# A change to a kernel

A Trainium2 kernel in raw Bass. Each change is traced through the code before it is run; then its result is given, and at the end why.

## The inputs

From the reference program:

~~~python
D_MODEL = 1024
BATCH = 1
SEQ = 512
DEPTH = 1
N_META = 16
BLOCK = 128
WINDOW = 128
HEAD_DIM = 64
A_HEADS = D_MODEL // 256
A_V_DIM = 2 * HEAD_DIM
A_WIDTH = A_HEADS * A_V_DIM
B_HEADS = D_MODEL // 128
B_KV_HEADS = max(1, B_HEADS // 4)
B_GROUP = B_HEADS // B_KV_HEADS
B_WIDTH = B_HEADS * HEAD_DIM
D_FF = -(-8 * D_MODEL // (3 * 256)) * 256
EPS = 1e-6
QA_W = A_HEADS * 2 * HEAD_DIM
KA_W = A_HEADS * 2 * HEAD_DIM
VA_W = A_WIDTH
QB_W = B_WIDTH
KB_W = B_KV_HEADS * HEAD_DIM
VB_W = B_KV_HEADS * HEAD_DIM
GATE_W = D_MODEL
PROJ_W = QA_W + KA_W + VA_W + QB_W + KB_W + VB_W + 2 * GATE_W
DEPTH_2 = 2
N_A_LAYERS = (DEPTH_2 + 1) // 2
N_C_LAYERS = DEPTH_2 // 2
D_FF_2 = 4 * D_MODEL
NEG = -1e30
CONV_WIDTH = D_MODEL // 2
CONV_GROUPS = 8
CONV_K = 3
MLA_HEADS = 8
MLA_NOPE = 64
MLA_ROPE = 32
MLA_V = 64
MLA_KV_RANK = 256
MLA_Q_RANK = 3 * MLA_KV_RANK
ROPE_THETA = 10000.0
MLA_Q_BLOCK = 128
A_IN = 3 * CONV_WIDTH + MLA_Q_RANK + MLA_KV_RANK + MLA_ROPE
NSA_HEADS = 16
def setup_inputs(seed=0):
    out = dict(first_inputs(seed))
    for name, value in second_inputs(seed + 1).items():
        if name != "x":
            out[name + "_2"] = value
    return out
def setup_inputs(seed=0):
    import zlib
    import numpy as np
    out = dict(_drawn_inputs(seed))
    spreads = {}
    factors = {'subln_gain': 3.862,
     'sink_logits': 8.0,
     'a_q_norm_2': 8.0,
     'a_kv_norm_2': 4.289,
     'c_cmp_pe_k_2': 8.0}
    for name, (base, spread) in spreads.items():
        noise = np.random.default_rng([zlib.crc32(name.encode()), seed]).standard_normal(out[name].shape)
        drawn = base * np.exp(spread * noise) if base else spread * noise
        out[name] = __import__('jax').numpy.asarray(drawn.astype(out[name].dtype))
    for name, factor in factors.items():
        out[name] = (out[name] * factor).astype(out[name].dtype)
    return out
~~~

## The kernel

This version passes the check below. Parts that the changes do not touch are left out, as marked.

~~~python
from contextlib import ExitStack
import numpy as np
import concourse.bass as bass
from concourse import mybir
from concourse.alu_op_type import AluOpType as ALU
ACT = mybir.ActivationFunctionType
AX = mybir.AxisListType
F32 = mybir.dt.float32
F16 = mybir.dt.float16
BF16 = mybir.dt.bfloat16
P = 128
T = 512
NQ = T // P
M = 16
TM = T + M
D = 1024
KD = D // P
HD = 64
FF1 = 2816
KFF1 = FF1 // P
FF2 = 4096
KFF2 = FF2 // P
EPS = 1e-6
WS = 64.0
NEG = -1e30
NCMP = 31
NCP = 32
CL = 32
LINIT = 0.2
MLA_SCALE = 96.0 ** -0.5
TPU = 8
# ... lines 32 to 40 stand in the diff
    def tile(self, j, k):
        if self.name in LEADS and j < LEAD:
            return self.tau0 + k * LEAD + j
        return self.tau0 + (j * self.k + k if self.kind == "T" else k * self.width)
class Plan:
    def __init__(self):
        self.st, self.order = {}, []
        self.o = self.tau = self.ms = 0
        self.out_ms, self.unit_ms, self.out_tau, self.marks = [], {}, [], set()
        for name, kind, n, k, width in STAGES:
# ... lines 51 to 63 left out
            else:
                for t in range(n):
                    for kk in range(k):
                        tau = self.tau + kk * width
                        last = kk == k - 1
# ... lines 69 to 75 left out
                        if ends:
                            self.unit_ms[tau // TPU] = self.ms
# ... lines 78 to 83 stand in the diff
            self.r[name] = at
# ... lines 85 to 95 left out
    def step(self, tau, width, last):
# ... lines 97 to 104 left out
        if ends:
# ... lines 106 to 127 stand in the diff
           ("mb", 8), ("p2", 8), ("mc", 8), ("p3", 8), ("md", 8)]
NORM = {n: i for i, (n, _) in enumerate(SQUARES)}
PL = Plan()
# ... lines 131 to 143 left out
        self.kind, self.j, self.half, self.b = kind, j, half, b
# ... lines 145 to 147 left out
        self.last = half == 1 and b == kind.branches - 1
        self.extra = kind.extra and self.last
        self.c, self.u, self.lse, self.y = c, u, lse, y
        self.n_units = len(self.keys) + self.extra
# ... lines 152 to 197 left out
RUNS = make_runs()
# ... lines 199 to 212 left out
def head_rows(half):
    return slice(half * HD, (half + 1) * HD)
def aux_part(half):
    return head_rows(1 - half)
def group_of(j, half):
    return 2 * (j // 4) + half
# ... lines 219 to 240 left out
    half = 16
# ... lines 242 to 251 left out
        for half in range(2):
# ... lines 253 to 268 left out
        for half in range(2):
# ... lines 270 to 279 left out
        for kb in range(NQ):
# ... lines 281 to 286 left out
    for kb in range(NQ):
# ... lines 288 to 314 left out
def build_program(nc, x_in, stream, consts, params, aux, out):
    ctx = ExitStack()
    with ctx:
        def sb(name, shape, dt=F32):
            return ctx.enter_context(nc.sbuf_tensor(name, shape, dt))
        def sem(name):
            return ctx.enter_context(nc.semaphore(name))
# ... lines 322 to 327 left out
        xa = [xx[:, :, 0, :], xx[:, :, 1, :]]
        sq = sb("sq", [P, 2, TM])
        acc = sb("acc", [P, TM])
        rs = sb("rs", [P, TM])
# ... lines 332 to 351 left out
        cst = sb("cst", [P, 2])
# ... lines 353 to 392 left out
        q1w, at = view(at, [8, T], F16)
        q2w, at = view(at, [8, T], F16)
# ... lines 395 to 402 left out
        ya_, yb_ = ([a[:, :, x, :] for x in range(2)] for a in (ya4, yb4))
# ... lines 404 to 408 left out
        mx, at = pair(at, [KD, T])
        vzm = xx[:, :, :, :].rearrange("p a b c -> p (a b c)").bitcast(F32)[:, 0:NQ * 12 * HD].rearrange(
            "p (a b c) -> p a b c", a=NQ, b=4)
        cqs, at = pair(at, [6, T])
        cks, at = pair(at, [2, T])
        qr, at = view(at, [3, T])
# ... lines 415 to 425 left out
        k1h, at = view(at, [2, 4, T], F16)
# ... lines 427 to 437 left out
        hid = [hid16[:, (1 + n) * P:(2 + n) * P].rearrange("p (a b) -> p a b", a=2) for n in range(2)]
# ... lines 439 to 478 left out
                q = {"diff": q2d, "win": q2w, "nsa": q2h}[t.kind.name][:, t.tile, :]
# ... lines 480 to 485 left out
        pS = ctx.enter_context(nc.psum_tensor("pS", [P, 4, 512], F32))
        pT = ctx.enter_context(nc.psum_tensor("pT", [P, 2, 512], F32))
        pO = ctx.enter_context(nc.psum_tensor("pO", [P, 2, 512], F32))
# ... lines 489 to 498 left out
        evicted = sem("evicted")
# ... lines 500 to 550 left out
        S = PL.st
# ... lines 552 to 557 stand in the diff
            return pT[:, 0, :] if c % 2 else pS[:, 3, :]
# ... lines 559 to 610 left out
        def _(pe):
            unit = [-1]
            def weights(tau, n=1):
# ... lines 614 to 616 left out
                    unit[0] = u
# ... lines 618 to 629 stand in the diff
                    tau = s.tile(j, k)
                    wh, wl = weights(tau)
                    ah, al = rhs(0, k), rhs(1, k)
                    f, l = k == 0, k == s.k - 1
                    if meta is not None:
                        mps, mr = meta
                        pe.matmul(mps, wh, mr(0, k), start=f, stop=False)
                        pe.matmul(mps, wh, mr(1, k), start=False, stop=False)
                        pe.matmul(mps, wl, mr(0, k), start=False, stop=l)
                    pe.matmul(ps, wh, ah, start=f, stop=False)
                    pe.matmul(ps, wh, al, start=False, stop=False)
                    mm = pe.matmul(ps, wl, ah, start=False, stop=l)
                    if (tau, 0) in PL.marks:
                        mm.then_inc(mm_done, 1)
            def out_N(s, lhs, meta=None):
# ... lines 645 to 651 stand in the diff
                        wh, wl = weights(tau, s.width)
                        f, l = k == 0, k == s.k - 1
                        if meta is not None and t == 0:
                            pe.matmul(meta, lhs(0, k)[:, T:TM], wh, start=f, stop=False)
                            pe.matmul(meta, lhs(0, k)[:, T:TM], wl, start=False, stop=False)
                            pe.matmul(meta, lhs(1, k)[:, T:TM], wh, start=False, stop=l)
                        pe.matmul(ps, lhs(0, k)[:, a], wh, start=f, stop=False)
                        pe.matmul(ps, lhs(0, k)[:, a], wl, start=False, stop=False)
# ... lines 660 to 670 stand in the diff
                        if k == 0:
# ... lines 672 to 684 stand in the diff
                    pe.matmul(pO[0:M, 1, 4:5], acc[:, T:TM], ones[:, 0:1], start=True, stop=True)
                for t in range(NQ):
                    mm = pe.matmul(pO[:, 1, t:t + 1], acc[:, t * P:(t + 1) * P], ones[:, 0:1], start=True, stop=True)
                mm.then_inc(norm_mm, 1)
            def norm_spread(name, meta=False):
# ... lines 690 to 692 left out
                pe.matmul(pT[:, 1, :], ones[:, :], diag[:, 0:T], start=True, stop=True).then_inc(norm_wide, 1)
# ... lines 694 to 780 left out
                    e = (t.tile + (8 if t.kind.name == "win" else 0)) // 2 - 1
# ... lines 782 to 790 left out
            def attention(run):
                for kind, n, c in run.pre:
                    extra_scores(kind, n, c)
                for s in range(-run.ahead, run.n):
                    t, nxt = run.at(s), run.at(s + run.ahead)
                    if t is not None and (t.b == 0):
                        pe.wait_ge(lse_rows, t.lse + 1)
                    e = run.ended(s - 2)
                    if e is not None and e.kind.name == "diff":
                        sum_squares(e.j)
                    for i in range(run.steps(s)):
                        if t is not None and i < t.n_units:
                            key_scores(t, i)
                        if i == 1 and run.turned(s):
                            turn_lse(run.turned(s))
                        if nxt is not None and i < len(nxt.nat):
                            nat_scores(nxt, i)
                        if t is not None and i < t.n_units and t.u + i >= run.u0 + 2:
# ... lines 809 to 828 stand in the diff
            pe.wait_ge(rhs_ready, PL.r["kb"] + 1)
# ... lines 830 to 832 left out
            for n in range(KD):
                out_T(S[f"mrg_ga{n}"], 0, xr)
                out_T(S[f"mrg_gb{n}"], 0, xr)
                if n == 0:
                    pe.wait_ge(rhs_ready, PL.r["mrg"])
                out_T(S[f"mrg_a{n}"], 0, of(ya_))
# ... lines 839 to 852 stand in the diff
            out_T(S["kr"], 0, xr)
            norm_sum("ckv")
            out_T(S["cq"], 0, xr)
            norm_spread("ckv")
            def rope(n, o):
                pe.wait_ge(evicted, o + 1)
                if n == 2:
                    pe.wait_ge(rope_done, 1)
                pe.matmul(rope_bank(n), swap[:, :], qr[:, (2, 0, 1)[n], :], start=True, stop=True).then_inc(rope_mm, 1)
# ... lines 862 to 866 left out
            for j in range(2):
                out_T(S["kn"], j, of(cks))
            norm_sum("cq")
# ... lines 870 to 882 stand in the diff
            pe.wait_ge(evicted, S["qn"].o0 + NQ)
            attention(RUNS["mla"])
            pe.wait_ge(rhs_ready, PL.r["p1"])
            for j in range(KD):
# ... lines 887 to 908 stand in the diff
                    rh, rl = (z[q][:, 2 * c:2 * c + 2, k:k + 16 * (NCMP - 1) + 1:16] for q in range(2))
# ... lines 910 to 917 left out
                    if (tau, 0) in PL.marks:
# ... lines 919 to 926 stand in the diff
            bank_free(s.o0)
# ... lines 928 to 934 stand in the diff
                mm = pe.matmul(ps, hh, wl, start=False, stop=True)
# ... lines 936 to 942 stand in the diff
# ... lines 943 to 945 left out
            mlp(1, "p3", "h1", "md")
# ... lines 947 to 955 stand in the diff
                        act.wait_ge(mm_done, PL.unit_ms[u - WR])
                    act.activation(w_hi[:, u % WR, :], w_raw[:, u % RAW, :], ACT.Copy, scale=WS).then_inc(hi_split, 1)
                    n_hi[0] += 1
            def out_of(s, j=0):
                split_hi(PL.out_tau[s.o0 + j], most=splits(s, j))
            def hi(r, dst, a, scale=1.0):
                act.activation(dst, a, ACT.Identity, scale=scale).then_inc(rhs_hi, 1)
            def hi_parts(name, dst):
                for n, (a, j) in enumerate(dst):
                    out_of(S[name], n)
                    act.wait_ge(evicted, S[name].o0 + n + 1)
# ... lines 967 to 978 left out
            def head_parts(name, j, dst):
                out_of(S[name], j)
                act.wait_ge(evicted, S[name].o0 + j + 1)
                for half in range(2):
                    rows = head_rows(half)
                    ins = act.activation(dst(half)[rows], src[rows, j % 2, :], ACT.Identity)
                ins.then_inc(rhs_hi, 1)
# ... lines 986 to 1011 left out
                act.wait_ge(lse_in, t.tile + 1 + (8 if t.kind.name == "win" else 0))
# ... lines 1013 to 1015 left out
                    act.wait_ge(lse_sum, t.tile + 1 + (8 if t.kind.name == "win" else 0))
# ... lines 1017 to 1019 left out
                    if t.kind.name == "nsa" and t.tile == 0:
# ... lines 1021 to 1028 left out
            def y_hi(t, dst):
                act.wait_ge(unit_av, t.u + t.n_units)
                hi(PL.r[t.kind.rhs] + t.j, dst[0][:, t.j, :], y_bank(t.y))
            def y_square(t):
                act.wait_ge(unit_av, t.u + t.n_units)
# ... lines 1034 to 1042 left out
                act.activation(sq[:, 1, 0:T], sq[:, 1, 0:T], ACT.Exp, scale=-0.5).then_inc(y_rstd, 1)
# ... lines 1044 to 1051 stand in the diff
                        act.wait_ge(sink_in, 1)
                        act.activation(sink_m[:, :, :], sink_m[:, :, :], ACT.Exp).then_inc(sink_exp, 1)
                pending = None
                for s in range(-run.ahead, run.n):
                    t, nxt = run.at(s), run.at(s + run.ahead)
                    for i in range(run.steps(s)):
                        if t is not None and i < t.n_units:
                            key_exp(t, i)
                        if pending is not None:
                            nat_exp(pending)
                            pending = None
                        if nxt is not None and i < len(nxt.nat):
                            pending = nxt.c + i
                        e = run.ended(s - 2)
                        if i == 0 and e is not None and e.kind.name == "diff":
                            y_power(e)
                        if i == 0 and run.summed(s):
                            log_sums(run.summed(s))
                        if i == 1 and run.joined(s):
                            exp_joined(run.joined(s))
                        e = run.ended(s - 1)
                        if i == 2 and e is not None and e.kind.name == "diff":
                            y_square(e)
                        e = run.ended(s - 3)
                        if i == 0 and e is not None and e.kind.name == "diff":
                            y_scaled_hi(e, dst["diff"])
# ... lines 1078 to 1083 stand in the diff
            for k in range(KD):
                square(k, X[:, k, :], TM)
# ... lines 1086 to 1091 stand in the diff
            act.activation(lam[:, 0:2], lam[:, 0:2], ACT.Exp).then_inc(act_out, 1)
# ... lines 1093 to 1108 stand in the diff
                    out_of(s)
                    act.wait_ge(evicted, s.o0 + 1)
# ... lines 1111 to 1113 left out
                act.wait_ge(computed, PL.s["mrg"] + n + 1)
                hi(PL.r["mrg"] + n, mg[0][:, n, :], src[:, n % 2, :], 0.5 / WS)
            for n in range(KD):
                out_of(S["wo"], n)
                act.wait_ge(evicted, S["wo"].o0 + n + 1)
# ... lines 1119 to 1121 left out
            for n in range(KFF1):
                out_of(S["ffgu"], 2 * n)
                act.wait_ge(evicted, S["ffgu"].o0 + 2 * n + 1)
# ... lines 1125 to 1143 left out
            for name, n_, dst in (("ckv", 2, cks), ("cq", 6, cqs)):
                for n in range(n_):
                    out_of(S[name], n)
                    act.wait_ge(evicted, S[name].o0 + n + 1)
# ... lines 1148 to 1155 left out
            for j in range(2):
                head_parts("kn", j, lambda half: km[:, 0, 2 * j + half, :])
# ... lines 1158 to 1167 stand in the diff
                hi(PL.r["qr"] + j, qrp[0][:, j, :], qr[:, j, :])
# ... lines 1169 to 1175 stand in the diff
                    act.wait_ge(evicted, s.o0 + n + 1)
# ... lines 1177 to 1194 left out
            for j in range(4):
                out_of(S["kvc"], j)
                act.wait_ge(evicted, S["kvc"].o0 + j + 1)
                hi(PL.r["z"] + j, z[0][:, j, :], src[:, j % 2, :])
# ... lines 1199 to 1204 stand in the diff
                act.activation(tmp[:, 2, 0:2 * NCMP], tmp[:, 2, 0:2 * NCMP], ACT.Tanh,
                               scale=0.7978845608028654).then_inc(act_out, 1)
                act.wait_ge(computed, PL.s["hid"] + c + 1)
# ... lines 1208 to 1215 stand in the diff
            out_of(S["cv2"], 0)
# ... lines 1217 to 1219 left out
            act.wait_ge(gate_in, 1)
# ... lines 1221 to 1233 stand in the diff
                split_lo(PL.out_tau[s.o0 + j], look=0)
                dve.wait_ge(mm_done, PL.out_ms[s.o0 + j])
            def link(ins):
                chain[0] += 1
                return ins.then_inc(dve_chain, 1)
            def sync():
# ... lines 1240 to 1246 stand in the diff
                                             in1=w_hi[:, u % WR, :], op0=ALU.mult, op1=ALU.subtract).then_inc(lo_split, 1)
                    n_lo[0] += 1
            def out_of(s, j=0):
# ... lines 1250 to 1256 stand in the diff
                dve.scalar_tensor_tensor(out=dst, in0=a, scalar=scale, in1=h, op0=ALU.mult,
# ... lines 1258 to 1266 left out
            def norm_rstd(name, n=D, meta=False, to=None):
# ... lines 1268 to 1270 left out
                dve.tensor_scalar(rt[:, 0, 0:NQ], pO[:, 1, 0:NQ], 1.0 / n, EPS, ALU.mult, ALU.add).then_inc(mean_ready, 1)
# ... lines 1272 to 1281 left out
            def norm_done(name):
                dve.wait_ge(rs_ready, NORM[name] + 1)
                sync()
# ... lines 1285 to 1290 left out
            def evict_scaled(s, j, dst, f, r=rs):
                ps = out_of(s, j)
                dve.scalar_tensor_tensor(out=dst, in0=ps, scalar=f, in1=r[:, 0:T], op0=ALU.mult,
                                         op1=ALU.mult).then_inc(evicted, 1)
# ... lines 1295 to 1334 left out
            def head_parts(name, n, hi_, lo_, again=None, f=1.0, r=rs):
                s, r0 = S[name], PL.r[name]
                for j in range(n + 1):
                    if j < n:
                        ps = out_of(s, j)
                        if last_lo[0]:
                            dve.wait_ge(rhs_ready, last_lo[0])
                        dve.scalar_tensor_tensor(out=src[:, j % 2, :], in0=ps, scalar=f, in1=r[:, 0:T], op0=ALU.mult,
                                                 op1=ALU.mult).then_inc(evicted, 1)
                    if j:
                        moved(s, j - 1)
                        head_lo(r0 + j - 1, lambda half: hi_(j - 1, half), lambda half: lo_(j - 1, half),
                                again and (lambda half: again(j - 1, half)), j - 1)
            def key_parts(name, b):
                head_parts(name, 2, lambda j, half: k1h[:, b, group_of(4 * j, half), :],
                           lambda j, half: k2h[head_rows(half), b, group_of(4 * j, half), :],
                           lambda j, half: k1h[aux_part(half), b, group_of(4 * j, half), :])
# ... lines 1352 to 1467 left out
            def y_to_mean(t):
                dve.wait_ge(y_summed, t.j + 1)
                dve.tensor_scalar(sq[:, 0, 0:T], pT[:, 1, :], 1.0 / P, EPS, ALU.mult, ALU.add).then_inc(y_mean, 1)
# ... lines 1471 to 1476 left out
            def y_scale(t):
# ... lines 1478 to 1481 left out
                dve.scalar_tensor_tensor(out=r1, in0=y_bank(t.y), scalar=lam[:, 3:4], in1=r0, op0=ALU.mult,
# ... lines 1483 to 1490 stand in the diff
                    extra_sum(kind, qi, n, c)
# ... lines 1492 to 1496 left out
                for s in range(-run.ahead, run.n):
                    t, nxt = run.at(s), run.at(s + run.ahead)
                    for i in range(run.steps(s)):
# ... lines 1500 to 1520 left out
                        if i == 0 and e is not None and e.kind.name == "diff":
                            y_scaled_lo(e, dst["diff"])
# ... lines 1523 to 1528 stand in the diff
            dve.wait_ge(par_loaded, 16)
            dve.wait_ge(x_loaded, 16)
            for k in range(KD):
                add_square("x0", k, TM)
# ... lines 1533 to 1538 stand in the diff
            norm("x0", meta=True, to=rn)
# ... lines 1540 to 1559 left out
            link(dve.tensor_tensor(lam[:, 2:3], lam[:, 1:2], lam[:, 0:1], ALU.subtract))
# ... lines 1561 to 1572 stand in the diff
                    meta_keys(km1d, km2d, 2 * h + half, half, mt[:, h * M:(h + 1) * M])
# ... lines 1574 to 1578 left out
            for t in range(NQ):
# ... lines 1580 to 1587 stand in the diff
            sync()
# ... lines 1589 to 1596 left out
            for t in range(NQ):
                ps = out_of(S["vb"], t).rearrange("p (a d) -> p a d", d=HD)[:, 0:2, :]
# ... lines 1599 to 1605 stand in the diff
                for c, name in enumerate(("a", "b")):
# ... lines 1607 to 1609 left out
                    dve.scalar_tensor_tensor(out=tmp[:, 2 + c, :], in0=tmp[:, c, :], scalar=1.0, in1=ps, op0=ALU.add,
                                             op1=ALU.mult).then_inc(evicted, 1)
# ... lines 1612 to 1614 left out
            def residual(s, n, f):
                ps = out_of(s, n)
                dve.scalar_tensor_tensor(out=X[:, n, 0:T], in0=ps, scalar=f, in1=X[:, n, 0:T], op0=ALU.mult,
                                         op1=ALU.add).then_inc(evicted, 1)
# ... lines 1619 to 1657 left out
                link(dve.tensor_scalar(tmp[:, 2, :], vpad[:, 2:2 + T], pcol("conv", 3 * n + 2), None, ALU.mult))
                for c in (1, 0):
                    sync()
                    link(dve.scalar_tensor_tensor(out=tmp[:, 2, :], in0=vpad[:, c:c + T], scalar=pcol("conv", 3 * n + c),
                                                  in1=tmp[:, 2, :], op0=ALU.mult, op1=ALU.add))
# ... lines 1663 to 1692 left out
            norm_rstd("cq", n=768)
# ... lines 1694 to 1715 stand in the diff
                        ps = out_of(s, n)
                        dve.tensor_scalar(m_view(m, n), ps, 1.0 / WS, None, ALU.mult).then_inc(evicted, 1)
# ... lines 1718 to 1749 left out
            for g in range(4):
                link(dve.memset(kc2[head_rows(g % 2), g, :], 0.0))
# ... lines 1752 to 1761 stand in the diff
                moved(S[name], 0)
# ... lines 1763 to 1771 left out
                                         op1=ALU.mult).then_inc(computed, 1)
# ... lines 1773 to 1779 stand in the diff
                    to = vz[:, t, :, :].rearrange("p b (g d) -> p (b g) d", g=2)[:, :, 2 * HD * half:2 * HD * half + HD]
# ... lines 1781 to 1783 left out
                ins.then_inc(evicted, 1)
# ... lines 1785 to 1799 left out
            ins.then_inc(evicted, 1)
# ... lines 1801 to 1808 left out
            ins.then_inc(evicted, 1)
# ... lines 1810 to 1814 left out
# ... lines 1815 to 1821 stand in the diff
        @block.sync
        def _(sp):
# ... lines 1824 to 1828 left out
            def units(lo, hi):
                rounds = (hi - lo) // RAW
                if rounds > 1:
                    with sp.Fori(0, rounds) as i:
                        for u in range(lo, lo + RAW):
                            sp.wait_ge(lo_split, i * RAW + (u - RAW + 1))
                            sp.dma_start(w_raw[:, u % RAW, :], stream[bass.ds(i * RAW + u, 1), :, :].rearrange("o p w -> (o p) w")).then_inc(raw_loaded[u % RAW], 16)
# ... lines 1836 to 1847 left out
            sp.wait_ge(mm_done, PL.out_ms[S["cv"].o0 - 1])
# ... lines 1849 to 1854 left out
            for half, a in ((0, HD), (1, 32)):
                for x in range(2):
                    sp.dma_start(km[a:a + 32, x, half::2, :], krp4[a:a + 32, x, :].unsqueeze(1).broadcast_to([32, 4, T])).then_inc(rope_laid, 16)
            ur = S["qr"].tau0 // TPU + 1 + LOOK + RAW
            units(uk, ur)
            for j in range(2):
                sp.wait_ge(rhs_ready, PL.r["qr"] + j + 1)
# ... lines 1862 to 1866 left out
            sp.wait_ge(mm_done, PL.out_ms[S["kvc"].o0 - 1])
# ... lines 1868 to 1872 left out
            for half in range(2):
                sp.dma_start(q2h[aux_part(half), half::2, :], aux[:, qa_ + half * N_YC * T:qa_ + (half + 1) * N_YC * T].rearrange("p (a b) -> p a b", a=N_YC)).then_inc(aux_loaded, 16)
# ... lines 1875 to 1889 left out
def pack_stream(i):
# ... lines 1891 to 1915 left out
    kc, vc, ks, vs, kw, vw = (cw[:, 1024 + 256 * n:1280 + 256 * n] for n in range(6))
# ... lines 1917 to 1928 left out
    cwo = i["c_w_out_2"][0].reshape(16, HD, D)
    s["cwo"] = np.concatenate([cwo[nsa_head(j, half)] for j in range(N_YC) for half in range(2)], 0)
    for lay in range(2):
        s[f"up{lay}"], s[f"dn{lay}"] = i["mlp_w1_2"][lay], i["mlp_w2_2"][lay]
    tiles = np.zeros((PL.n_units * TPU, P, P), np.float32)
    for st in PL.order:
        n = st.n if st.kind == "T" else st.width
        w = s[st.name].reshape(st.k, P, n, P)
        if st.name in LEADS:
            lead = w[:, :, :LEAD].transpose(0, 2, 1, 3).reshape(-1, P, P)
# ... lines 1939 to 1956 left out
    for lay in range(2):
# ... lines 1958 to 1960 left out
def kernel(**inputs):
# ... lines 1962 to 1968 left out
    args = [nc.dram_tensor(n, a.shape, F32 if a.dtype == np.float32 else F16, kind="ExternalInput").ap()
            for n, a in arrays.items()]
    args.append(nc.dram_tensor("out_t", (P, KD, T), F32, kind="ExternalOutput").ap())
# ... lines 1972 to 1975 left out
~~~

## The check

Each version is built for the chip and then run in the instruction-level simulator with its race detector on. The run must end, and the outputs must be finite and agree with the reference within bounds. A version can fail by a data race, a semaphore race, a deadlock, NaN or inf, wrong values, a read of memory that it has not written, or a refusal by the build. The simulator fills memory that was never written with NaN and refuses most reads of bytes that still belong to an earlier tile. The race detector takes semaphore waits and drains, with what follows from them, as order. Queue order serves between TensorE's matmuls and transposes, except in the row-tile case below; on another engine it does not order a compute instruction's write after an earlier compute instruction's read, whatever the distance. It also counts as data races, when nothing orders them, two engines on one PSUM bank and 32-partition quadrant, reads included; two matmuls from different row tiles of one tiling mode into one bank and quadrant; and two Pool instructions in which different Q7 cores both read or both write the same 16 partitions, the cores being counted from each operand's start partition. A wait on an engine's compute instruction covers its earlier compute instructions. Most reads of SBUF or PSUM bytes last written under another tensor's name are refused, padding included.

## Change 1, to the kernel above

~~~diff
--- before.py
+++ after.py
@@ -32,9 +32,11 @@
 UW = TPU * P
 RAW = 6
 WR = 8
-LOOK = 4
+LOOK = 6
 LEAD = 4
 LEADS = ("qa", "ffgu", "cv", "up0", "kvc", "up1")
+SIX = ("ffgu", "cv", "up0", "up1")
+SPARE = ("ks", "qb")
 class Stage:
     def __init__(self, name, kind, n, k, width, o0, tau0):
         self.name, self.kind, self.n, self.k, self.width, self.o0, self.tau0 = name, kind, n, k, width, o0, tau0
@@ -78,6 +80,20 @@
                 self.tau += k * width
                 self.o += n
         self.n_units = -(-self.tau // TPU)
+        self.bank, self.before = [], []
+        turn, last = 0, {}
+        for s in self.order:
+            for j in range(s.n):
+                if s.name in SIX:
+                    b = j % 6
+                elif s.name in SPARE:
+                    b = 4 + j if j < 2 else turn % 4
+                else:
+                    b = turn % 4
+                turn = b + 1 if b < 4 else turn
+                self.before.append(last.get(b, -1))
+                self.bank.append(b)
+                last[b] = s.o0 + j
         self.r = {}
         at = 0
         for name, n in RHS:
@@ -106,22 +122,22 @@
             self.unit_ms[tau // TPU] = self.ms
         self.tau += width
 STAGES = (
-    [("qa", "T", 4, KD, 1), ("ka", "T", 4, KD, 1), ("va", "N", NQ, KD, 4), ("qb", "T", 4, KD, 1),
+    [("qa", "T", 4, KD, 1), ("qb", "T", 4, KD, 1), ("ka", "T", 4, KD, 1), ("va", "N", NQ, KD, 4),
      ("kb", "T", 1, KD, 1), ("vb", "N", NQ, KD, 1)]
     + [x for n in range(KD) for x in ((f"mrg_ga{n}", "T", 1, KD, 1), (f"mrg_gb{n}", "T", 1, KD, 1),
                                       (f"mrg_a{n}", "T", 1, 4, 1), (f"mrg_b{n}", "T", 1, 4, 1))]
     + [("wo", "T", KD, KD, 1), ("ffgu", "T", 2 * KFF1, KD, 1), ("ffd", "T", KD, KFF1, 1),
        ("cv", "T", 12, KD, 1), ("ckv", "T", 2, KD, 1), ("kr", "T", 1, KD, 1), ("cq", "T", 6, KD, 1),
-       ("kn", "T", 4, 2, 1), ("vm", "N", NQ, 2, 4), ("qr", "T", 2, 6, 1), ("qn", "T", 4, 6, 1),
+       ("kn", "T", 4, 2, 1), ("qr", "T", 2, 6, 1), ("vm", "N", NQ, 2, 4), ("qn", "T", 4, 6, 1),
        ("awo", "T", KD, KD, 1), ("up0", "T", KFF2, KD, 1), ("dn0", "T", KD, KFF2, 1),
-       ("kvc", "T", 4, KD, 1), ("ks", "T", 2, KD, 1), ("ck1", "T", 1, CL, 1), ("cv1", "T", 1, CL, 1),
-       ("q2", "T", 8, KD, 1), ("kw", "T", 2, KD, 1), ("vv", "N", NQ, KD, 4),
+       ("kvc", "T", 4, KD, 1), ("ks", "T", 2, KD, 1), ("kw", "T", 2, KD, 1), ("ck1", "T", 1, CL, 1), ("cv1", "T", 1, CL, 1),
+       ("q2", "T", 8, KD, 1), ("vv", "N", NQ, KD, 4),
        ("ck2", "T", 1, 1, 1), ("cv2", "T", 1, 1, 1), ("gt", "N", NQ, KD, 1),
        ("cwo", "T", KD, KD, 1), ("up1", "T", KFF2, KD, 1), ("dn1", "T", KD, KFF2, 1)]
 )
-RHS = [("x0", 8), ("qa", 4), ("ka", 4), ("qb", 4), ("kb", 1), ("ya", 4), ("yb", 4), ("mrg", 8), ("x1", 8), ("ff", KFF1), ("xb", 8), ("conv", 4),
+RHS = [("x0", 8), ("qa", 4), ("qb", 4), ("ka", 4), ("kb", 1), ("ya", 4), ("yb", 4), ("mrg", 8), ("x1", 8), ("ff", KFF1), ("xb", 8), ("conv", 4),
        ("ckv", 2), ("cq", 6), ("kr", 1), ("kn", 4), ("qr", 2), ("qn", 4), ("ymla", 4), ("p1", 8), ("h0", KFF2), ("p2", 8), ("z", 4), ("pe", 1),
-       ("ks", 2), ("hid", 2), ("q2", 8), ("kw", 2), ("ynsa", 8), ("p3", 8), ("h1", KFF2)]
+       ("ks", 2), ("kw", 2), ("hid", 2), ("q2", 8), ("ynsa", 8), ("p3", 8), ("h1", KFF2)]
 SRC = [("mrg", 8), ("ff", KFF1), ("xb", 8), ("conv", 4), ("p1", 8), ("h0", KFF2), ("p2", 8), ("hid", 2),
        ("p3", 8), ("h1", KFF2), ("out", 8)]
 SQUARES = [("x0", 8), ("x1", 8), ("x2", 8), ("xb", 8), ("ckv", 2), ("cq", 6), ("ma", 8), ("p1", 8),
@@ -552,6 +568,11 @@
         def pcol(name, k=0, n=1):
             a = PARAM[name][0]
             return par[:, a + k:a + k + n]
+        def out_bank(o):
+            b = PL.bank[o]
+            return pS[:, b, :] if b < 4 else (pT, pO)[b - 4][:, 0, :]
+        def pe_bank(c):
+            return (pO, pT)[c][:, 1, 0:1]
         def rope_bank(n):
             return (pT, pO, pT)[n][:, 0, :]
         def nat_bank(c):
@@ -618,12 +639,12 @@
                 a = (tau % TPU) * P
                 return w_hi[:, u % WR, a:a + n * P], w_lo[:, u % WR, a:a + n * P]
             def bank_free(o):
-                if o >= 4:
-                    pe.wait_ge(evicted, o - 3)
+                if PL.before[o] >= 0:
+                    pe.wait_ge(evicted, PL.before[o] + 1)
             def out_T(s, j, rhs, n_cols=T, meta=None, rhs_wait=None):
                 o = s.o0 + j
                 bank_free(o)
-                ps = pS[:, o % 4, 0:n_cols]
+                ps = out_bank(o)[:, 0:n_cols]
                 for k in range(s.k):
                     if rhs_wait is not None:
                         pe.wait_ge(rhs_ready, rhs_wait + k + 1)
@@ -645,7 +666,7 @@
                 w = s.width * P
                 for t in range(NQ):
                     bank_free(s.o0 + t)
-                    ps = pS[:, (s.o0 + t) % 4, 0:w]
+                    ps = out_bank(s.o0 + t)[:, 0:w]
                     a = slice(t * P, (t + 1) * P)
                     for k in range(s.k):
                         tau = s.tile(0, k)
@@ -660,11 +681,12 @@
                         mm = pe.matmul(ps, lhs(1, k)[:, a], wh, start=False, stop=l)
                         if (tau, t) in PL.marks:
                             mm.then_inc(mm_done, 1)
-            def lead(s, name):
+            def of(a):
+                return lambda q, k: a[q][:, k, 0:T]
+            xr = of(xa)
+            def lead(s, name, then):
                 r = PL.r[name]
                 for k in range(s.k):
-                    if k == s.k - 1:
-                        norm_sum(name, name == "x0")
                     pe.wait_ge(rhs_ready, r + k + 1)
                     for j in range(LEAD):
                         o = s.o0 + j
@@ -672,13 +694,16 @@
                             bank_free(o)
                         tau = s.tile(j, k)
                         wh, wl = weights(tau)
-                        ps = pS[:, o % 4, :]
+                        ps = out_bank(o)
                         pe.matmul(ps, wh, xa[0][:, k, 0:T], start=k == 0, stop=False)
                         pe.matmul(ps, wl, xa[0][:, k, 0:T], start=False, stop=False)
                         mm = pe.matmul(ps, wh, xa[1][:, k, 0:T], start=False, stop=k == s.k - 1)
                         if (tau, 0) in PL.marks:
                             mm.then_inc(mm_done, 1)
+                norm_sum(name, name == "x0")
+                out_T(S[then], (LEAD if then in SIX else 0), xr)
                 norm_spread(name, name == "x0")
+                out_T(S[then], (LEAD if then in SIX else 0) + 1, xr)
             def norm_sum(name, meta=False):
                 pe.wait_ge(sq_summed, PL.q[name] + dict(SQUARES)[name])
                 if meta:
@@ -809,20 +834,18 @@
                             unit_values(t.u + i - 2)
                 unit_values(run.u1 - 2)
                 unit_values(run.u1 - 1)
-            def of(a):
-                return lambda q, k: a[q][:, k, 0:T]
-            xr = of(xa)
             xm = lambda q, k: xa[q][:, k, T:TM]
             full = lambda q, k: xa[q][:, k, :]
             pe.wait_ge(basics_ready, 1)
-            lead(S["qa"], "x0")
+            lead(S["qa"], "x0", "qb")
+            for j in range(2, 4):
+                out_T(S["qb"], j, xr)
             pe.wait_ge(rs_ready, 1)
             for j in range(4):
-                out_T(S["ka"], j, xr, meta=(pT[:, 0, j * M:(j + 1) * M], xm))
+                out_T(S["ka"], j, xr, meta=(pO[:, 1, (2 + j) * M:(3 + j) * M], xm))
             out_N(S["va"], full, meta=pT[0:M, 1, :])
-            for j in range(4):
-                out_T(S["qb"], j, xr)
             out_T(S["kb"], 0, xr, meta=(pO[:, 1, 0:M], xm))
+            pe.wait_ge(evicted, S["qb"].o0 + 2)
             out_N(S["vb"], full, meta=pO[0:M, 0, 0:P])
             pe.wait_ge(tables_ready, 1)
             pe.wait_ge(evicted, S["vb"].o0 + NQ)
@@ -839,14 +862,14 @@
                 out_T(S[f"mrg_b{n}"], 0, of(yb_))
             for j in range(KD):
                 out_T(S["wo"], j, of(mg), rhs_wait=None if j else PL.r["mrg"])
-            lead(S["ffgu"], "x1")
-            for j in range(LEAD, 2 * KFF1):
+            lead(S["ffgu"], "x1", "ffgu")
+            for j in range(LEAD + 2, 2 * KFF1):
                 out_T(S["ffgu"], j, xr)
             for j in range(KD):
                 out_T(S["ffd"], j, of(ffh), rhs_wait=None if j else PL.r["ff"])
             norm("x2")
-            lead(S["cv"], "xb")
-            for j in range(LEAD, 12):
+            lead(S["cv"], "xb", "cv")
+            for j in range(LEAD + 2, 12):
                 out_T(S["cv"], j, xr)
             for j in range(2):
                 out_T(S["ckv"], j, xr)
@@ -870,13 +893,12 @@
             for j in range(2, 4):
                 out_T(S["kn"], j, of(cks))
             norm_spread("cq")
-            out_N(S["vm"], lambda q, k: cks[q][:, k, :])
             out_T(S["qr"], 0, of(cqs), rhs_wait=PL.r["cq"])
             out_T(S["qr"], 1, of(cqs))
+            out_N(S["vm"], lambda q, k: cks[q][:, k, :])
             rope(1, S["qr"].o0)
-            out_T(S["qn"], 0, of(cqs))
             rope(2, S["qr"].o0 + 1)
-            for j in range(1, 4):
+            for j in range(4):
                 out_T(S["qn"], j, of(cqs))
             pe.wait_ge(zeroed, ZERO_MLA)
             pe.wait_ge(rope_laid, 16 * 12)
@@ -887,22 +909,22 @@
                 out_T(S["awo"], j, of(mx))
             norm("ma")
             def mlp(lay, p_in, h, m):
-                lead(S[f"up{lay}"], p_in)
-                for j in range(LEAD, KFF2):
+                lead(S[f"up{lay}"], p_in, f"up{lay}")
+                for j in range(LEAD + 2, KFF2):
                     out_T(S[f"up{lay}"], j, xr)
                 for j in range(KD):
                     out_T(S[f"dn{lay}"], j, of(ffh), rhs_wait=None if j else PL.r[h])
                 norm(m)
             mlp(0, "p1", "h0", "mb")
-            lead(S["kvc"], "p2")
+            lead(S["kvc"], "p2", "ks")
             for j in range(2):
-                out_T(S["ks"], j, xr)
+                out_T(S["kw"], j, xr)
             pe.wait_ge(rhs_ready, PL.r["ks"])
             for c, name in enumerate(("ck1", "cv1")):
                 s = S[name]
                 bank_free(s.o0)
-                ps = pS[:, s.o0 % 4, 0:2 * NCMP].rearrange("p (a n) -> p a n", a=2)
-                bs = pO[:, c, 0:1]
+                ps = out_bank(s.o0)[:, 0:2 * NCMP].rearrange("p (a n) -> p a n", a=2)
+                bs = pe_bank(c)
                 for k in range(CL):
                     tau = s.tile(0, k)
                     wh, wl = weights(tau)
@@ -919,8 +941,6 @@
                         mm.then_inc(mm_done, 1)
             for j in range(8):
                 out_T(S["q2"], j, xr)
-            for j in range(2):
-                out_T(S["kw"], j, xr)
             out_N(S["vv"], full)
             out_T(S["ck2"], 0, lambda q, k: hid[q][:, 0, 0:2 * NCMP], n_cols=2 * NCMP, rhs_wait=PL.r["hid"])
             s = S["cv2"]
@@ -928,7 +948,7 @@
             pe.wait_ge(rhs_ready, PL.r["hid"] + 2)
             wh, wl = weights(s.tau0)
             for a in range(2):
-                ps = pS[0:NCMP, s.o0 % 4, a * P:(a + 1) * P]
+                ps = out_bank(s.o0)[0:NCMP, a * P:(a + 1) * P]
                 hh, hl = (hid[q][:, 1, a * NCMP:(a + 1) * NCMP] for q in range(2))
                 pe.matmul(ps, hh, wh, start=True, stop=False)
                 pe.matmul(ps, hl, wh, start=False, stop=False)
@@ -936,7 +956,7 @@
             mm.then_inc(mm_done, 1)
             out_N(S["gt"], full)
             pe.wait_ge(evicted, S["gt"].o0 + NQ)
-            pe.wait_ge(rhs_ready, PL.r["kw"] + 2)
+            pe.wait_ge(rhs_ready, PL.r["q2"] + 8)
             pe.wait_ge(aux_loaded, 16 * 10)
             attention(RUNS["nsa"])
             pe.wait_ge(rhs_ready, PL.r["p3"])
@@ -947,9 +967,10 @@
         @block.scalar
         def _(act):
             n_hi = [0]
+            stop = [S["mrg_ga0"].tau0]
             def split_hi(tau_last, look=LOOK, most=WR):
                 need, most = tau_last // TPU + 1, n_hi[0] + most
-                while n_hi[0] < min(need + look, max(need, most), PL.n_units):
+                while n_hi[0] < min(max(need, min(need + look, stop[0] // TPU)), max(need, most)):
                     u = n_hi[0]
                     act.wait_ge(raw_loaded[u % RAW], 16 * (u // RAW + 1))
                     if u >= WR:
@@ -1044,8 +1065,8 @@
             def y_scaled_hi(t, dst):
                 act.wait_ge(y_scaled, t.j + 1)
                 hi(PL.r[t.kind.rhs] + t.j, dst[0][:, t.j, :], src[:, t.j % 2, :])
-            def attention(run, dst, look_tau):
-                split_hi(look_tau)
+            def attention(run, dst, look_tau, stop_tau):
+                stop[0] = stop_tau
                 for n, (kind, _, c) in enumerate(run.pre):
                     extra_exp(kind, c, n)
                     if kind == "win":
@@ -1078,6 +1099,8 @@
                         e = run.ended(s - 1)
                         if i == 2 and e is not None and e.kind.name != "diff":
                             y_hi(e, dst[e.kind.name])
+                    if s >= run.n - WR:
+                        split_hi(look_tau, most=1)
                 y_hi(run.slots[-1], dst[run.slots[-1].kind.name])
             act.wait_ge(x_loaded, 16)
             act.wait_ge(par_loaded, 16)
@@ -1086,6 +1109,7 @@
                 hi(PL.r["x0"] + k, xa[0][:, k, :], X[:, k, :], pcol("g_mix", k))
                 if k % 2:
                     split_hi(0, k // 2)
+            split_hi(PL.out_tau[S["qb"].o0 + 1], look=0)
             act.wait_ge(basics_ready, 1)
             norm_copy("x0", meta=True)
             act.wait_ge(tanh_in, 1)
@@ -1093,16 +1117,16 @@
             for j in range(4):
                 head_parts("qa", j, lambda half: q1d[:, 2 * j + half, :])
             for j in range(4):
+                head_parts("qb", j, lambda half: q1w[:, 2 * j + half, :])
+            for j in range(4):
                 head_parts("ka", j, lambda half: k1d[:, 2 * j + half, :])
             for t in range(NQ):
                 out_of(S["va"], t)
-            for j in range(4):
-                head_parts("qb", j, lambda half: q1w[:, 2 * j + half, :])
             head_parts("kb", 0, lambda half: k1w[:, half, :])
             for t in range(NQ):
                 out_of(S["vb"], t)
             act.preload_act_table_set("natural_log_exp_and_others")
-            attention(RUNS["mix"], {"diff": ya_, "win": yb_}, S["mrg_ga0"].tau0)
+            attention(RUNS["mix"], {"diff": ya_, "win": yb_}, S["mrg_ga0"].tau0, S["awo"].tau0)
             for n in range(KD):
                 for c, name in enumerate(("ga", "gb")):
                     s = S[f"mrg_{name}{n}"]
@@ -1158,10 +1182,10 @@
             norm_copy("cq")
             for j in range(2, 4):
                 head_parts("kn", j, lambda half: km[:, 0, 2 * j + half, :])
+            for j in range(2):
+                out_of(S["qr"], j)
             for t in range(NQ):
                 out_of(S["vm"], t)
-            for j in range(2):
-                out_of(S["qr"], j)
             out_of(S["qn"], 0)
             for j in range(2):
                 act.wait_ge(rope_done, 2 + j)
@@ -1169,7 +1193,7 @@
             for j in range(4):
                 head_parts("qn", j, lambda half: qm[:, 0, 2 * j + half, :])
             act.preload_act_table_set("natural_log_exp_and_others")
-            attention(RUNS["mla"], {"mla": [mx[0][:, 4:8, :], mx[1][:, 4:8, :]]}, S["awo"].tau0)
+            attention(RUNS["mla"], {"mla": [mx[0][:, 4:8, :], mx[1][:, 4:8, :]]}, S["awo"].tau0, S["cwo"].tau0)
             def post_norm(s, m, g_in=None, p_name=None):
                 for n in range(KD):
                     out_of(s, n)
@@ -1199,6 +1223,8 @@
             hi(PL.r["pe"], pe_s[0], pcol("pe", 0, 64))
             for j in range(2):
                 head_parts("ks", j, lambda half: k1h[:, 0, group_of(4 * j, half), :])
+            for j in range(2):
+                head_parts("kw", j, lambda half: k1h[:, 1, group_of(4 * j, half), :])
             for c, name in enumerate(("ck1", "cv1")):
                 out_of(S[name], 0)
                 act.wait_ge(tanh_in, 1 + c + 1)
@@ -1208,8 +1234,6 @@
                 hi(PL.r["hid"] + c, hid[0][:, c, 0:2 * NCMP], src[:, c, 0:2 * NCMP], 0.5)
             for j in range(8):
                 head_parts("q2", j, lambda half: q1h[:, 2 * j + half, :])
-            for j in range(2):
-                head_parts("kw", j, lambda half: k1h[:, 1, group_of(4 * j, half), :])
             for t in range(NQ):
                 out_of(S["vv"], t)
             out_of(S["ck2"], 0)
@@ -1221,13 +1245,14 @@
             act.activation(gate_t[:, 0, :, :], gates, ACT.Exp, scale=-1.0).then_inc(gate_exp, 1)
             act.wait_ge(gate_exp, 1)
             act.activation(gates, gate_t[:, 0, :, :], ACT.Ln, bias=ones[:, 0:1]).then_inc(gate_ln, 1)
-            attention(RUNS["nsa"], {"nsa": [x[:, :, 0:T] for x in xa]}, S["cwo"].tau0)
+            attention(RUNS["nsa"], {"nsa": [x[:, :, 0:T] for x in xa]}, S["cwo"].tau0, PL.n_units * TPU)
             post_norm(S["cwo"], "mc", "g_mpre1", "p3")
             mlp(1, "p3", "h1")
             post_norm(S["dn1"], "md")
         @block.vector
         def _(dve):
             n_lo = [0]
+            stop = [S["mrg_ga0"].tau0]
             chain = [0]
             last_lo = [0]
             def formed(s, j):
@@ -1240,7 +1265,7 @@
                 dve.wait_ge(dve_chain, chain[0])
             def split_lo(tau_last, look=LOOK, most=WR):
                 need, most = tau_last // TPU + 1, n_lo[0] + most
-                while n_lo[0] < min(need + look, max(need, most), PL.n_units):
+                while n_lo[0] < min(max(need, min(need + look, stop[0] // TPU)), max(need, most)):
                     u = n_lo[0]
                     dve.wait_ge(hi_split, u + 1)
                     dve.scalar_tensor_tensor(out=w_lo[:, u % WR, :], in0=w_raw[:, u % RAW, :], scalar=WS,
@@ -1250,7 +1275,7 @@
                 o = s.o0 + j
                 split_lo(PL.out_tau[o], most=splits(s, j))
                 dve.wait_ge(mm_done, PL.out_ms[o])
-                return pS[:, o % 4, :]
+                return out_bank(o)
             def lo(r, dst, a, h, scale=1.0):
                 last_lo[0] = r + 1
                 dve.wait_ge(rhs_hi, r + 1)
@@ -1483,8 +1508,8 @@
                                          op1=ALU.mult).then_inc(y_scaled, 1)
             def y_scaled_lo(t, dst):
                 lo(PL.r[t.kind.rhs] + t.j, dst[1][:, t.j, :], src[:, t.j % 2, :], dst[0][:, t.j, :])
-            def attention(run, dst, look_tau):
-                split_lo(look_tau)
+            def attention(run, dst, look_tau, stop_tau):
+                stop[0] = stop_tau
                 for n, (kind, qi, c) in enumerate(run.pre):
                     extra_max(kind, qi, n, c)
                 for n, (kind, qi, c) in enumerate(run.pre):
@@ -1523,6 +1548,8 @@
                         e = run.ended(s - 1)
                         if i == 2 and e is not None and e.kind.name != "diff":
                             y_lo(e, dst[e.kind.name])
+                    if s >= run.n - WR:
+                        split_lo(look_tau, most=1)
                 y_lo(run.slots[-1], dst[run.slots[-1].kind.name])
             dve.memset(ones[:, :], 1.0)
             dve.memset(half_neg[:, :], -0.5).then_inc(basics_ready, 1)
@@ -1533,6 +1560,7 @@
                 lo(PL.r["x0"] + k, xa[1][:, k, :], X[:, k, :], xa[0][:, k, :], pcol("g_mix", k))
                 if k % 2:
                     split_lo(0, k // 2)
+            split_lo(PL.out_tau[S["qb"].o0 + 1], look=0)
             dve.wait_ge(const_loaded, 16)
             link(dve.tensor_copy(ident[:, :], stage_c[:, CONST["ident"][0]:CONST["ident"][1]]))
             sync()
@@ -1561,12 +1589,14 @@
             link(dve.tensor_scalar(lam[:, 3:4], pcol("g_sub"), 1.0 - LINIT, None, ALU.mult))
             sync()
             link(dve.tensor_scalar(nlam[:, :], lam[:, 2:3], -LINIT, None, ALU.add))
+            head_parts("qb", 4, lambda j, half: q1w[:, 2 * j + half, :], lambda j, half: q1w[aux_part(half), 2 * j + half, :],
+                       lambda j, half: q2w[head_rows(half), 2 * j + half, :], 0.125)
             dve.wait_ge(zeroed, ZERO_DIFF)
             head_parts("ka", 4, lambda j, half: k1d[:, 2 * j + half, :], lambda j, half: k2d[head_rows(half), 2 * j + half, :],
                        lambda j, half: k1d[aux_part(half), 2 * j + half, :])
             mt = tmp[:, 3, :]
             for h in range(4):
-                link(dve.tensor_tensor(mt[:, h * M:(h + 1) * M], pT[:, 0, h * M:(h + 1) * M], rs[:, T:TM], ALU.mult))
+                link(dve.tensor_tensor(mt[:, h * M:(h + 1) * M], pO[:, 1, (2 + h) * M:(3 + h) * M], rs[:, T:TM], ALU.mult))
             sync()
             for h in range(4):
                 for half in range(2):
@@ -1580,8 +1610,6 @@
                 evict_N(S["va"], t, vd[:, 0, t, :], T, rn[:, t:t + 1])
                 moved(S["va"], t)
                 link(dve.tensor_scalar(vd[:, 1, t, :], vd[:, 0, t, :], nlam[:, :], None, ALU.mult))
-            head_parts("qb", 4, lambda j, half: q1w[:, 2 * j + half, :], lambda j, half: q1w[aux_part(half), 2 * j + half, :],
-                       lambda j, half: q2w[head_rows(half), 2 * j + half, :], 0.125)
             formed(S["kb"], 0)
             dve.wait_ge(zeroed, ZERO_WIN)
             link(dve.tensor_tensor(mt[:, 0:M], pO[:, 1, 0:M], rs[:, T:TM], ALU.mult))
@@ -1599,7 +1627,7 @@
                 dve.tensor_scalar(vw[:, t, :].rearrange("p (a d) -> p a d", d=HD)[:, 0::2, :], ps, rn[:, t:t + 1], None,
                                   ALU.mult).then_inc(evicted, 1)
             sync()
-            attention(RUNS["mix"], {"diff": ya_, "win": yb_}, S["mrg_ga0"].tau0)
+            attention(RUNS["mix"], {"diff": ya_, "win": yb_}, S["mrg_ga0"].tau0, S["awo"].tau0)
             for n in range(KD):
                 for c, name in enumerate(("ga", "gb")):
                     evict(S[f"mrg_{name}{n}"], 0, tmp[:, c, :])
@@ -1694,22 +1722,22 @@
             link(dve.memset(vzm[:, :, :, HD:2 * HD], 0.0))
             head_parts("kn", 4, lambda j, half: km[:, 0, 2 * j + half, :], lambda j, half: km[head_rows(half), 1, 2 * j + half, :],
                        None, 1.0, rsq)
+            norm_done("cq")
+            for j in range(2):
+                evict_scaled(S["qr"], j, qr[:, j, :], MLA_SCALE)
             for t in range(NQ):
                 ps = out_of(S["vm"], t).rearrange("p (j a d) -> p j a d", j=4, a=2)
                 for half in range(2):
                     ins = dve.tensor_scalar(vzm[:, t, :, 2 * half * HD:(2 * half + 1) * HD], ps[:, :, half, :], rnk[:, t:t + 1], None,
                                             ALU.mult)
                 ins.then_inc(evicted, 1)
-            norm_done("cq")
-            for j in range(2):
-                evict_scaled(S["qr"], j, qr[:, j, :], MLA_SCALE)
             for j in range(2):
                 moved(S["qr"], j)
                 rope(1 + j)
                 lo(PL.r["qr"] + j, qrp[1][:, j, :], qr[:, j, :], qrp[0][:, j, :])
             head_parts("qn", 4, lambda j, half: qm[:, 0, 2 * j + half, :], lambda j, half: qm[head_rows(half), 1, 2 * j + half, :],
                        None, MLA_SCALE)
-            attention(RUNS["mla"], {"mla": [mx[0][:, 4:8, :], mx[1][:, 4:8, :]]}, S["awo"].tau0)
+            attention(RUNS["mla"], {"mla": [mx[0][:, 4:8, :], mx[1][:, 4:8, :]]}, S["awo"].tau0, S["cwo"].tau0)
             def post_norm(s, m, g_post, next_, g_in=None):
                 for n in range(KD + 1):
                     if n < KD:
@@ -1752,10 +1780,11 @@
             link(dve.memset(vcz, 0.0))
             link(dve.memset(vz, 0.0))
             key_parts("ks", 0)
+            key_parts("kw", 1)
             nc2 = 2 * NCMP
             for c, name in enumerate(("ck1", "cv1")):
                 ps = out_of(S[name], 0)
-                link(dve.tensor_scalar(cst[:, c:c + 1], pO[:, c, 0:1], 1.0 / WS, None, ALU.mult))
+                link(dve.tensor_scalar(cst[:, c:c + 1], pe_bank(c), 1.0 / WS, None, ALU.mult))
                 sync()
                 dve.tensor_scalar(tmp[:, 0, 0:nc2], ps[:, 0:nc2], 1.0 / WS, cst[:, c:c + 1], ALU.mult,
                                   ALU.add).then_inc(evicted, 1)
@@ -1773,7 +1802,6 @@
                 lo(PL.r["hid"] + c, hid[1][:, c, 0:nc2], src[:, c, 0:nc2], hid[0][:, c, 0:nc2], 0.5)
             head_parts("q2", 8, lambda j, half: q1h[:, 2 * j + half, :], lambda j, half: q1h[aux_part(half), 2 * j + half, :],
                        lambda j, half: q2h[head_rows(half), 2 * j + half, :], 0.125)
-            key_parts("kw", 1)
             for t in range(NQ):
                 ps = out_of(S["vv"], t).rearrange("p (c d) -> p c d", d=2 * HD)
                 for half in range(2):
@@ -1815,7 +1843,7 @@
             sync()
             dve.tensor_scalar(gates, gates, -38.0, None, ALU.max).then_inc(gate_in, 1)
             dve.wait_ge(cbias_loaded, 16)
-            attention(RUNS["nsa"], {"nsa": [x[:, :, 0:T] for x in xa]}, S["cwo"].tau0)
+            attention(RUNS["nsa"], {"nsa": [x[:, :, 0:T] for x in xa]}, S["cwo"].tau0, PL.n_units * TPU)
             post_norm(S["cwo"], "mc", "g_post1", "p3", "g_mpre1")
             mlp(1, "p3", "h1", "md")
             post_norm(S["dn1"], "md", "g_mpost1", "out")
~~~

### Trace

Step 1. The hunks in order.
- LOOK goes from 4 to 6; SIX and SPARE are new.
- Plan gains `bank` and `before`: the bank of each output (0..3 in pS, 4 = pT[:,0], 5 = pO[:,0]) and that bank's previous output.
- STAGES/RHS: qb moves before ka, qr before vm, kw after ks.
- `out_bank`, `pe_bank` are new; `bank_free` waits `evicted >= before+1`; out_T, out_N and lead use `out_bank`.
- lead issues norm_sum after its loop, then one output, norm_spread, and another output.
- PE: ka's meta moves to pO[:,1,32:96], an evicted wait precedes vb, and qr, kw, ck1 and cv2 are re-ordered or re-banked. The wait before nsa becomes q2+8.
- ACT and DVE: a `stop` cap is added in split_hi/split_lo, attention takes `stop_tau` and splits one unit per slot near its end, a `look=0` split follows x0, and the part order follows the stages.
- DVE reads ka's meta and the pe products at their new places. The printed sync block is unchanged, but it uses LOOK and `S["qr"].tau0`.

Step 2. Banks at the start. qa takes 0,1,2,3 (turn 4). qb takes 4,5, then 0,1 (turn 2). ka takes 2,3,0,1; va 2,3,0,1; kb 2. Outputs qb0 and qb1 have before = -1 and sit in pT[:,0] and pO[:,0]. norm_sum and norm_spread use pO[:,1] and pT[:,1], which are other banks. ka's meta is written after `pe.wait_ge(rs_ready, 1)`.

Could kb's meta in pO[:,1,0:16] collide with DVE reading ka's meta in the same bank? kb0 has before = va0, so PE waits until va0 is evicted. DVE evicts va0 after the `mt` reads, and a wait on that instruction covers the earlier ones. vb's meta in pO[:,0] is preceded by `pe.wait_ge(evicted, S["qb"].o0 + 2)`. Only one meta group is open at a time, so a bank-wide clear of has_written bits (the Trainium skill's PSUM page) destroys no partial sum.

Step 3. Does eviction order match the counter? DVE now handles qa, qb, ka, va, kb, vb; later kn, qr, vm, qn; later ks, kw, ck1, cv1, q2, vv. PE issues in the same orders, so each `before+1` names the right eviction.

Step 4. Tile positions. qa ends at 32, qb 64, ka 96, va 128, kb 136, vb 144, mrg 336, wo 400, ffgu 752, ffd 928, cv 1024, ckv 1040, kr 1048, cq 1096, kn 1104, qr 1116, vm 1124, qn 1148, awo 1212. vm's groups start at 1116 (offset 4 in its unit) and 1120 (offset 0), so neither crosses a unit. Lines 51 to 63 are left out. Rounding stages up to whole units would keep qr.tau0 a multiple of 8, since every earlier stage length is one.

Step 5. Can a lead starve, with two outputs now around norm_spread? For x0 both engines split through tau 47, unit 5: six units, no ring reuse. For ffgu, tiles 400..447 reach unit 55; wo's last tau 399 gives need 50, and 50+6 covers units up to 55. For cv, 975//8 = 121, and need 116+6 = 122 covers it. For up0, tau 1259 is unit 157, and need 152+6 = 158 covers it. `splits` is left out, so its pacing stays unseen. The larger LOOK suits these leads.

Step 6. The cap. `min(max(need, min(need + look, stop[0] // TPU)), max(need, most))` means that splitting passes stop only by need. First `stop` is 144//8 = unit 18. Near the end of mix, `split_lo(144, most=1)` has need 19 and can advance up to 25 over eight slots. Ring reuse there needs units 10..16 consumed, which happens before attention. From the mix run on, `stop[0]` is `S["awo"].tau0` = 1148, so stop//8 = 143. It becomes the cwo position only on entry to mla's attention.

Step 7. Does the loader, whose text did not change, agree with that cap? It has `ur = S["qr"].tau0 // TPU + 1 + LOOK + RAW`, then `units(uk, ur)`, and only then `sp.wait_ge(rhs_ready, PL.r["qr"] + j + 1)`. With the new order, ur = 138+1+6+6 = 151. The last unit loaded is 150. A load of unit u waits `lo_split >= u - RAW + 1`, as the printed loop shows. The tail for a remainder is left out, but a six-slot raw buffer needs the same condition. For unit 150 the wait is 145.

In the old code qr.tau0 was 1112, ur = 150, and the last wait was 144 = 139+1+4. That was exactly the look-ahead of `out_of(S["qr"], 0)`, uncapped. The new wait, 145 = need 139 + LOOK 6, assumes the same uncapped look-ahead.

Step 8. What does DVE actually reach before mla?
- qr0: last tau 1109, need 139; min(145, 143) = 143, so n_lo is at most 143.
- qr1: tau 1115, need 140; 143.
- vm: last tau 1123, need 141; 143.
- qn0: tau 1129, need 142; 143.
- qn3: tau 1147, need 144; max(144, 143) = 144.

No printed split before attention asks for more. The counter therefore stops at 144, one below 145. If padding rounded stages to units, qr plus vm plus qn would span 6 units: need reaches q+6 against a wait of q+7, short by one again.

Step 9. Can attention supply the missing unit? On DVE, `stop[0] = stop_tau` lifts the cap, but `split_lo(look_tau, most=1)` runs only at the end of a slot with `s >= run.n - WR`. With 4 tiles and 2 halves, mla appears to have 8 slots, so the first call would come after slot 0's work. That work needs scores from PE. PE stands before attention at `pe.wait_ge(rope_laid, 16 * 12)`.

Step 10. Who raises rope_laid to 192? The kr loop issues 2 x 2 = 4 transfers before units(uk, ur). The other eight fit the q rope parts, two j by four, after the rhs_ready qr waits on SP; lines 1862 to 1866 are left out, but the count of 12 and the position leave them there. SP is stuck in units at lo_split 145 and does not reach them. DVE waits for PE's scores, PE waits for rope_laid, and SP waits for lo_split: a closed cycle. ACT cannot break it, since lo_split is incremented by DVE alone.

Step 11. Remaining places. `pe_bank(1)` is pT[:,1], freed by the p2 norm before PE's rhs_ready ks wait. kw's parts are split before q2's, so the wait on q2+8 covers kw. At kvc the cap is 1958//8 = 244, while ks ends in unit 221, so it does not bind. cv10 and cv11 in pT[:,0] and pO[:,0] are evicted before rope(0), which waits on kr. None of these shows an earlier fault.

Step 12. Weighing. The capped look-ahead yields at most 144 split units before mla, while SP demands 145 ahead of the q rope transfers that PE needs. This follows from counts and holds on every schedule. The uncertainty lies in left-out lines (the plan's padding, the tail of `units`). The forecast is a hang before the mla attention.

Verdict before the run: it deadlocks (chance of passing: 7 in 100).

### Result

The version deadlocked.

~~~text
DeadlockException: Deadlock detected!
simulate(): machine quiescent with 32 timeline(s) still parked — deadlock:
  core 0 I-114: parked on SemWait { wait: SyncWait { sync_type: semaphore, id: 122, ant_name: Some("mean_ready"), wait_mode: sem_ge_imm, wait_value: Some(7), wait_reg: None }, receive_overhead_ns: 35 }
  core 0 I-13218: parked on SemWait { wait: SyncWait { sync_type: semaphore, id: 155, ant_name: Some("nat_maxed"), wait_mode: sem_ge_imm, wait_value: Some(59), wait_reg: None }, receive_overhead_ns: 8 }
[cut]
~~~

## Trying a fix

Steps 7 to 10 hold. `mean_ready` 7 is the `ma` norm, behind mla. `nat_maxed` 59 is likely the first mla maximum, behind `rope_laid`. The loader demands `lo_split` 145 while DVE stops at 144, so `ur` needs the cap of 143 as well.

~~~diff
--- before.py
+++ after.py
@@ -1884,5 +1884,5 @@
                 for x in range(2):
                     sp.dma_start(km[a:a + 32, x, half::2, :], krp4[a:a + 32, x, :].unsqueeze(1).broadcast_to([32, 4, T])).then_inc(rope_laid, 16)
-            ur = S["qr"].tau0 // TPU + 1 + LOOK + RAW
+            ur = min(S["qr"].tau0 // TPU + 1 + LOOK, S["awo"].tau0 // TPU) + RAW
             units(uk, ur)
             for j in range(2):
~~~

`ur` becomes 149, so the last load before the q rope transfers waits for `lo_split` 143. DVE reaches at least that through `qn`, without those transfers. Unit 148 is then loaded, beyond the 144 units split before attention. The next range starts at 149; its printed loop accepts any start, but its tail is unseen. A later loader limit or a race in the nsa part, hidden by this hang, remains the main risk. Chance of passing: 77 in 100.

The patched version passed the check.

The run confirms that the lower `ur` ends the deadlock and that nothing hidden behind it fails; the patched version was not run on a chip. The patch cures the fault: the last wait is 143, which DVE reaches without the rope transfers. It gives up loading units 149 and 150 ahead of them. What comes after those transfers was guessed from left-out lines. Raising `stop[0]` on ACT and DVE before `qn` is another place, not run.

## Why change 1 failed

The rule comes from the code: a semaphore wait must be met by increments that do not depend on it. Before the change no `stop` held the splits back, so the sync engine's wait and DVE's look-ahead both followed `LOOK` and met. A chip would likely hang too (not run), as the Trainium skill's page on debugging hangs says of unsatisfiable waits.

The trace in hindsight. The forecast was right. Steps 7 and 8 decided it, and their counts come out the same when recounted; steps 9 and 10 close the cycle.

Step 4 is false in "every earlier stage length is one": each `mrg_a` and `mrg_b` is 4 tiles. Its conclusion survives, since each pair sums to 8 and padding would round each to 8.

Step 9's eight slots, step 10's place for the other eight rope transfers, and the padding and `units` tail rested on left-out lines. The patched version, which lowers only `ur`, settles that this bound was the fault. Its pass also shows that the banks, meta areas and leads of steps 2, 5 and 11 hold in the simulator.

To carry over. When a change caps how far one engine runs ahead, recompute every wait on another engine whose constant assumed the uncapped look-ahead, and compare it with the largest count reachable without anything that stands behind that wait.
